# A change to a kernel

A Trainium2 kernel in Tile. Each change is traced through the code before it is run; then its result is given, and at the end why.

## The inputs

From the reference program:

~~~python
D_MODEL = 1024
BATCH = 1
SEQ = 256
DEPTH = 1
HEAD_DIM = 64
SB_HEADS = (D_MODEL // 2) // HEAD_DIM
DIFF_HEADS = (D_MODEL // 2) // (2 * HEAD_DIM)
SB_WIDTH = SB_HEADS * HEAD_DIM
DIFF_WIDTH = DIFF_HEADS * 2 * HEAD_DIM
MIX_WIDTH = SB_WIDTH + DIFF_WIDTH
IN_WIDTH = 3 * MIX_WIDTH
D_FF = -(-8 * D_MODEL // (3 * 256)) * 256
Q_BLOCK = 128
ROPE_THETA = 10000.0
NORM_EPS = 1e-6
SUBLN_EPS = 1e-5
DEPTH_2 = 2
N_Q_HEADS = 8
N_KV_HEADS = 2
Q_PER_KV = N_Q_HEADS // N_KV_HEADS
WINDOW = 128
ATTN_BLOCK = 128
ATTN_Q_WIDTH = N_Q_HEADS * HEAD_DIM
ATTN_KV_WIDTH = N_KV_HEADS * HEAD_DIM
N_RET_HEADS = 8
RET_KEY_DIM = 32
RET_VAL_DIM = 64
RET_CHUNK = 128
RET_QK_WIDTH = N_RET_HEADS * RET_KEY_DIM
RET_V_WIDTH = N_RET_HEADS * RET_VAL_DIM
D_FF_DENSE = 2816
N_EXPERTS = 8
TOP_K = 2
D_FF_EXPERT = 1408
N_DENSE_LAYERS = (DEPTH_2 + 1) // 2
N_MOE_LAYERS = DEPTH_2 // 2
IN_WIDTH_2 = sum(IN_SIZES)
DEEPNORM_ALPHA = (2 * DEPTH_2) ** 0.25
DEEPNORM_BETA = (8 * DEPTH_2) ** -0.25
def setup_inputs(seed=0):
    out = dict(first_inputs(seed))
    for name, value in second_inputs(seed + 1).items():
        if name != "x":
            out[name + "_2"] = value
    return out
def setup_inputs(seed=0):
    import zlib
    import numpy as np
    out = dict(_drawn_inputs(seed))
    spreads = {}
    factors = {'diff_q_norm_g': 4.317,
     'diff_k_norm_g': 5.42,
     'lambda_q1': 55.884,
     'lambda_k2': 2.822,
     'diff_subln_g': 4.792,
     'ffn_norm_g': 4.291,
     'ln_emb_g_2': 2.692,
     'ln_emb_b_2': 2.697,
     'b_gate_2': 52.355,
     'sink_logits_2': 61.75,
     'decay_fwd_2': 21.896,
     'decay_bwd_2': 22.016,
     'w_o_attn_2': 2.729,
     'router_b_2': 52.558}
    for name, (base, spread) in spreads.items():
        noise = np.random.default_rng([zlib.crc32(name.encode()), seed]).standard_normal(out[name].shape)
        drawn = base * np.exp(spread * noise) if base else spread * noise
        out[name] = jnp.asarray(drawn.astype(out[name].dtype))
    for name, factor in factors.items():
        out[name] = (out[name] * factor).astype(out[name].dtype)
    return out
~~~

## The kernel

This version passes the check below. Parts that the changes do not touch are left out, as marked.

~~~python
import math
from collections import deque
from itertools import cycle
from contextlib import ExitStack
import numpy as np
import concourse.bass as bass
import concourse.tile as tile
from concourse import mybir
from concourse._compat import with_exitstack
import concourse._compat as _compat
def _warn_once_fixed(msg, *args, **kwargs):
    kwargs.pop("level", None)
# ... lines 13 to 24 left out
P = 128
# ... lines 26 to 30 left out
NE = 8
NEG = -1.0e30
ALPHA = 4.0 ** 0.25
# ... lines 34 to 37 left out
PLACES = NE + 1 + MORE
KEEP = 3 * P
EXP_LN = "natural_log_exp_and_others"
YROW = [0] + [i * (P + 1) + 64 for i in range(1, NE)]
YROWS = YROW[-1] + P + 1
_C = {}
def _const_pack():
# ... lines 45 to 63 left out
    half = 32
    inv = (np.float32(10000.0) ** (-np.arange(half, dtype=np.float32) / np.float32(half))).astype(np.float32)
# ... lines 66 to 73 left out
    for n, a in cols.items():
# ... lines 75 to 77 left out
        arrs.append(a)
# ... lines 79 to 95 left out
class Weights:
    def __init__(self, b, plan):
        self.b, self.plan = b, plan
        self.pieces, self.where = [], []
        for i, (name, r0, kt, c0, n, perm, phase) in enumerate(plan or []):
            for k in range(0, kt, rows_of(n)):
                self.pieces.append((i, k, min(rows_of(n), kt - k), n, perm))
                self.where.append(phase)
# ... lines 104 to 108 left out
        self.raw, self.conv = {}, {}
# ... lines 110 to 113 left out
        self.arenas = [b.rawt]
        self.rp = 0, 0
        self.room = [max(1024, p[3]) for p in self.pieces]
        self.pos = {}
        self.at = 0
        self.dry = plan is None
        self.list = []
        self.ap = None
    def want(self, name, r0, kt, c0, n, perm=False):
        if self.dry:
            self.list.append((name, r0, kt, c0, n, perm, (self.b.nphase, self.b.extra, self.b.tail)))
            return [(min(rows_of(n), kt - k), Null(), Null()) for k in range(0, kt, rows_of(n))]
        out = []
        for k in range(0, kt, rows_of(n)):
# ... lines 128 to 131 left out
            h, l = self.conv.pop(self.used)
            out.append((kn, h, l))
# ... lines 134 to 137 left out
    def room_for(self):
        name, _, kt, _, n, _, _ = self.plan[self.nraw]
        m = kt * n if name[0][:3] == "moe" else 2048
        r, at = self.rp
        for _ in range(len(self.arenas) + 1):
            if at + m <= self.arenas[r].shape[-1]:
                break
            r, at = (r + 1) % len(self.arenas), 0
# ... lines 146 to 151 stand in the diff
        slot = self.room_for()
        self.rp = slot[0], slot[2]
        raw = self.arenas[slot[0]][:, slot[1]:slot[1] + kt * n].rearrange("p (k c) -> p k c", k=kt)
        w = self.ap(name)
        w = w[r0:r0 + kt * P, c0:c0 + n].rearrange("(k p) c -> p k c", p=P)
        step = 2 if i == 0 and len(self.plan) > 1 else kt
        for k in range(0, kt, step):
            self.b.nc.sync.dma_start(raw[:, k:k + step], w[:, k:k + step])
        self.raw[i] = raw, slot
        self.nraw += 1
    def convert(self):
# ... lines 163 to 166 left out
        src = self.raw[i][0][:, k:k + kn]
        if self.where[self.nconv] is None:
# ... lines 169 to 176 left out
        else:
            assert self.where[self.nconv] == self.b.nphase
            hi, lo = (self.b.tmp.tile([P, 2, 512], F32R, name="wx", tag="wx", bufs=2 * self.b.extra)
# ... lines 180 to 187 left out
        if perm:
            for j in range(kn):
                s = src[:, j].rearrange("p (g i d) -> p i g d", g=2, i=4)
                h, o = (v[:, j, :n].rearrange("p (i g d) -> p i g d", g=2, i=4) for v in (hi, lo))
                nc.scalar.activation(h, s, AF.Copy)
                nc.vector.tensor_sub(o, s, h)
        else:
            nc.scalar.activation(hi[:, :kn, :n], src, AF.Copy)
# ... lines 196 to 199 left out
        if not self.left[i]:
            self.raw.pop(i)
    def pump(self, first=False):
# ... lines 203 to 207 left out
        for _ in range(1 if self.nconv > self.used + 1 else 2):
# ... lines 209 to 212 left out
        while self.nraw < len(self.plan) and self.room_for():
            if self.b.place is None and isinstance(self.plan[self.nraw][0][1:][-1], str):
# ... lines 215 to 218 left out
        for _ in range(0 if self.dry else n):
            self.convert()
    def free(self):
        w = self.where[self.nconv]
        if w is not None and abs(w) != self.b.nphase:
# ... lines 224 to 226 left out
        if w is None:
# ... lines 228 to 232 left out
        at = self.at if self.at + m <= PIECES * 1024 else 0
        return at, at + m
    def clear(self, done):
        at, end = self.spot()
        return all(self.pos[i][1] <= at or self.pos[i][0] >= end
                   for i in range(done, self.nconv) if self.where[i] is None)
class Build:
    def __init__(self, tc, ctx, a, out, stop=None, start=None, plan=None):
        self.tc, self.nc, self.a, self.out = tc, tc.nc, a, out
        self.stop, self.start = stop, start
        pool = lambda name, bufs, **kw: ctx.enter_context(tc.tile_pool(name=name, bufs=bufs, **kw))
        self.const = pool("const", 1)
        self.rawt = pool("raw", 1).tile([P, RAW_BUFS * 2048], F32, name="raw")
# ... lines 246 to 254 left out
        self.W = Weights(self, plan)
        self.W.ap = self.weight
# ... lines 257 to 262 left out
    def weight(self, name):
        ap = self.a[name[0]]
        for i in name[1:]:
            if isinstance(i, str):
                if i not in self.regs:
                    t, j = self.place if i[0] == "p" else self.order, int(i[1:])
                    self.regs[i] = self.nc.sync.value_load(t[0:1, j:j + 1], min_val=0, max_val=NE - 1)
# ... lines 270 to 273 left out
    def phase(self, name, b4, b2, b1, extra=0, ahead=99, tail=0):
# ... lines 275 to 277 left out
        if self.tmp is not None:
            self.tmpcm.__exit__(None, None, None)
        self.tmpcm = self.tc.tile_pool(name=name, bufs=1, reuse_waits="tile")
        self.tmp = self.tmpcm.__enter__()
        self.nb = {"b4": b4, "b2": b2, "b1": b1}
    def spawn(self, g, delay=0):
        def late():
            for _ in range(delay):
                yield
            yield from g
        t = late()
        self.threads.append(t)
        return t
    def step(self):
        for t in list(self.threads):
            if next(t, "end") == "end":
# ... lines 294 to 314 left out
    def _b(self, shape, name, dt, tag, cap):
# ... lines 316 to 319 left out
        t = self.tmp.tile([P, cap], dt, name=name, tag=tag, bufs=self.nb[tag])
# ... lines 321 to 323 left out
    def b2(self, shape, name, dt=F32):
        return self._b(shape, name, dt, "b2", 512)
    def b1(self, shape, name, dt=F32):
        return self._b(shape, name, dt, "b1", 256)
    def vtile(self, name):
        return self.act.tile([P, D], F32, name=name, tag="vec", bufs=3)
# ... lines 330 to 335 left out
    def c(self, n, a=0, b=None):
# ... lines 337 to 339 left out
        return t[:, s + a:e if b is None else s + b]
    def xT_tiles(self, name="xT"):
        h = self.act.tile([P, KD, S], F32R, name=name + "h", tag="xTh", bufs=2)
        l = self.act.tile([P, KD, S], F32R, name=name + "l", tag="xTl", bufs=2)
        return h, l
    def nat_tiles(self, name):
        return [self.act.tile([P, D], F32, name=f"{name}{t}", tag="xnat", bufs=2) for t in range(2)]
# ... lines 347 to 357 left out
    def natural(self, name, c0, n, x, r0=0, kt=KD, k0=0, ps=None, start=True, stop=True, between=None,
                pieces=False, work=None):
        if ps is None:
# ... lines 361 to 421 left out
    def split(self, hi, lo, src, scale=None):
        nc = self.nc
        if scale is None:
            nc.scalar.activation(hi, src, AF.Copy)
            nc.vector.tensor_sub(lo, src, hi)
        else:
            nc.scalar.activation(hi, src, AF.Copy, scale=scale)
            nc.vector.scalar_tensor_tensor(lo, src, scale, hi, op0=OP.mult, op1=OP.subtract)
    def to_T(self, x, src, t, k0=0, nk=KD, scale=None, s0=0, late=None):
        ts = slice(t * P, (t + 1) * P)
        for g in range(0, nk, 4):
# ... lines 433 to 437 left out
            if late is None:
                self.split(hi, lo, ps, scale)
            else:
                self.nc.scalar.activation(hi, ps, AF.Copy)
                late.append(lambda a=(lo, ps, hi): self.nc.vector.tensor_sub(*a))
    def rstd(self, out, ms, eps, n=1):
        nc = self.nc
        nc.gpsimd.tensor_scalar(out, ms, eps, None, op0=OP.add)
        nc.gpsimd.tensor_tensor(out, out, self.mhalf[:, :n], op=OP.pow)
    def vec(self, src, name="vec", eng=None):
        t = self.vtile(name)
        (eng or self.nc.gpsimd).dma_start(t, src[None, :].to_broadcast([P, D]))
        return t
    def bcast(self, src, n, name):
        t = self.small.tile([P, n], F32, name=name, bufs=2)
        self.nc.gpsimd.dma_start(t, src[None, :].to_broadcast([P, n]))
        return t
    def rms_half(self, st, x, hf, dve=False):
        if hf == 0:
            st["ms"] = self.small.tile([P, 2], F32, name="ms")
            st["h"] = self.vtile("h")
        sl = slice(hf * 512, (hf + 1) * 512)
        if dve:
            self.nc.vector.scalar_tensor_tensor(st["h"][:, sl], x[:, sl], 1.0 / 1024.0, x[:, sl], op0=OP.mult,
                                                op1=OP.mult, accum_out=st["ms"][:, hf:hf + 1])
        else:
            self.nc.scalar.activation(st["h"][:, sl], x[:, sl], AF.Square, scale=1.0 / 32.0,
                                      accum_out=st["ms"][:, hf:hf + 1])
    def rms_apply(self, st, x, g):
        nc = self.nc
        ms, h = st["ms"], st["h"]
        rs = self.small.tile([P, 1], F32, name="rs")
        nc.gpsimd.tensor_scalar(rs, ms[:, 0:1], ms[:, 1:2], 1e-6, op0=OP.add, op1=OP.add)
        nc.gpsimd.tensor_tensor(rs, rs, self.mhalf[:, :1], op=OP.pow)
        for i in range(2):
            sl = slice(i * 512, (i + 1) * 512)
            nc.vector.scalar_tensor_tensor(h[:, sl], x[:, sl], rs, g[i] if isinstance(g, list) else g[:, sl],
                                           op0=OP.mult, op1=OP.mult)
        return h
    def ln_half(self, st, x, hf):
        if hf == 0:
            st["st"] = self.small.tile([P, 2, 6], F32, name="lnst")
        self.nc.vector.bn_stats(st["st"][:, hf], x[:, hf * 512:(hf + 1) * 512])
    def ln_stats(self, st):
        mv = self.small.tile([P, 2], F32, name="lnmv")
        self.nc.vector.bn_aggr(mv, st["st"])
        rs = self.small.tile([P, 1], F32, name="rs")
        self.rstd(rs, mv[:, 1:2], 1e-5)
        return mv, rs
    def ln_apply(self, st, x, g, b, o=None, store=None):
        nc = self.nc
        mv, rs = st["mv"] if "mv" in st else self.ln_stats(st)
        o = x if o is None else o
        for i in range(2):
            sl = slice(i * 512, (i + 1) * 512)
            nc.vector.scalar_tensor_tensor(o[:, sl], x[:, sl], mv[:, 0:1], g[:, sl], op0=OP.subtract, op1=OP.mult)
            nc.vector.scalar_tensor_tensor(o[:, sl], o[:, sl], rs, b[:, sl], op0=OP.mult, op1=OP.add)
            if store:
                store(sl, o[:, sl])
    def residual(self, x, scale, ln):
        vecs, st = [], [{}, {}]
        def finish(t, hf=None, ps=None):
            if t is None:
                if ln:
                    vecs.extend(self.vec(v) for v in ln)
                return
            if hf is None:
                if ln:
                    self.ln_apply(st[t], x[t], *vecs)
                return
            sl = slice(hf * 512, (hf + 1) * 512)
            if scale == 1.0:
                self.nc.vector.tensor_add(x[t][:, sl], x[t][:, sl], ps)
            else:
                self.nc.vector.scalar_tensor_tensor(x[t][:, sl], x[t][:, sl], scale, ps, op0=OP.mult, op1=OP.add)
            if ln:
                self.ln_half(st[t], x[t], hf)
        return finish
    def transition(self, gen, acc, finish, T):
        W = self.W
        for t, hf in gen:
            late = []
# ... lines 520 to 531 left out
        W.budget = 0 if T else None
    def setup(self):
# ... lines 534 to 537 left out
        for hf in range(2):
            sl = slice(hf * 512, (hf + 1) * 512)
# ... lines 540 to 586 left out
        for hf in range(2):
# ... lines 588 to 596 left out
    def swiglu_dense(self, xT, T, w1, w3, w2, finish, nextT):
# ... lines 598 to 605 left out
        acc = hT = None
        chunks = [(0, 512), (512, 512), (1024, 256)] + [(c, 512) for c in range(1280, DFF, 512)]
        for i, (c0, n) in enumerate(chunks):
# ... lines 609 to 621 left out
            if i:
# ... lines 623 to 625 left out
                if acc is None:
                    acc = self.accs()
# ... lines 628 to 667 left out
    def block1(self):
# ... lines 669 to 680 left out
        for t in range(2):
            st = {}
# ... lines 683 to 697 left out
        self.W.budget = 0
# ... lines 699 to 727 left out
        acc = self.accs()
        for _ in self.down(wo, acc, 0, 512, [v[:, 0:4] for v in mixT], True, False):
# ... lines 730 to 732 left out
        st, h2 = [{}, {}], {}
        xT2 = self.xT_tiles()
        def finish(t, hf=None, ps=None):
            if hf is None:
                h2[t] = self.rms_apply(st[t], x[t], g2)
                return
            sl = slice(hf * 512, (hf + 1) * 512)
            nc.vector.tensor_add(x[t][:, sl], x[t][:, sl], ps)
            self.rms_half(st[t], x[t], hf)
# ... lines 742 to 753 left out
        def T(t, late=None):
# ... lines 755 to 763 left out
        nc.scalar.activation(sq, ps, AF.Square, scale=0.125)
# ... lines 765 to 800 left out
        nc.scalar.activation(ab, ab, AF.Exp, scale=-1.0)
# ... lines 802 to 828 left out
        for _ in range(3 * t):
# ... lines 830 to 881 left out
        nc.scalar.activation(sq, o, AF.Square, scale=128.0 ** -0.5)
# ... lines 883 to 892 left out
    def log_sigmoid(self, x, shape, name):
# ... lines 894 to 896 left out
        nc.scalar.activation(e, e, AF.Exp, scale=-1.0)
# ... lines 898 to 901 left out
    def decays(self, l):
        lgs = []
        for nm in ("decay_bwd_2", "decay_fwd_2"):
# ... lines 905 to 907 left out
            lgs.append(lg)
            yield
        self.lgs = lgs
    def mixer(self, l, xT, T, finish, nextT):
# ... lines 912 to 917 left out
        tD = self.spawn(self.decays(l), 1)
# ... lines 919 to 923 left out
        for t in range(2):
            pv = ps[t].rearrange("p (h d) -> p h d", h=8)
            mu = self.small.tile([P, 8], F32, name="rvmu")
            nc.vector.tensor_reduce(mu, pv, axis=AX.X, op=OP.add)
# ... lines 928 to 930 left out
            rv.append(v)
# ... lines 932 to 934 left out
        for j in range(2):
            sl = slice(2 * j, 2 * j + 2)
            self.split(aq[0][up, sl], aq[2][up, sl], ps[j][up], 0.125)
            self.split(aq[2][dn, sl], aq[1][dn, sl], ps[j][dn], 0.125)
# ... lines 939 to 950 left out
        tw = [self.spawn(self.windowed(t, aq, ak, sink, yT), 1 + 2 * t) for t in range(2)]
# ... lines 952 to 956 left out
        nc.scalar.activation(self.av, tp, AF.Copy)
# ... lines 958 to 972 left out
        def ret_gate(i):
            d = "fb"[i]
            ps = self.natural(w, 1792 + 512 * i, 512, xT)
            for t in range(2):
                sg[d, t] = self.b2([512], "sg" + d)
                nc.scalar.activation(sg[d, t], ps[t], AF.Copy)
# ... lines 979 to 981 left out
        tr = self.spawn(self.retention(tD, rq, rk, rv, sg, yT), 1)
# ... lines 983 to 991 left out
        def gated(j, name, y):
            nc.scalar.activation(gate[j], gate[j], AF.Tanh, scale=0.5)
            ps = self.transposed((name, l), j % 2 * 512, 512, y, kt=4)
            for i in range(2):
                g = gate[j][:, 2 * i:2 * i + 2]
                nc.vector.scalar_tensor_tensor(g, g, 1.0, ps[i], op0=OP.add, op1=OP.mult)
        merge_gate(2)
        for hf in range(2):
# ... lines 1000 to 1003 left out
        for hf in range(2):
# ... lines 1005 to 1007 left out
            for i in range(2):
                nc.vector.tensor_add(cut(gate[hf], i), cut(gate[hf], i), cut(gate[2 + hf], i))
                nc.scalar.activation(cut(hi, i), cut(gate[hf], i), AF.Copy, scale=0.5)
# ... lines 1011 to 1013 left out
        acc = self.accs()
        for _ in self.down(("w_out_2", l), acc, 0, 512, [v[:, 0:4] for v in mT], True, False):
            pass
        finish(None)
        self.transition(self.down(("w_out_2", l), acc, 512, 512, [v[:, 4:8] for v in mT], False, True),
                        acc, finish, nextT)
    def beside(self, dst, src):
        self.nc.sync.dma_start(dst.bitcast(F32), src.bitcast(F32))
    def pairs(self, ps, scale, twice):
        nc = self.nc
        hi = self.b4([4, S], "rp", F32R)
        lo = self.b4([4, S], "rp", F32R) if twice else self.b2([2, S], "rp", F32R)
        hi, lo = ([v[:, 2 * i:2 * i + 2] for i in range(n)] for v, n in ((hi, 2), (lo, 1 + twice)))
        nc.scalar.activation(hi[0], ps, AF.Copy, scale=scale)
        nc.scalar.activation(hi[1], hi[0], AF.Copy)
        nc.vector.scalar_tensor_tensor(lo[0], ps, scale, hi[0], op0=OP.mult, op1=OP.subtract)
# ... lines 1030 to 1039 left out
    def windowed(self, t, aq, ak, sink, yT):
# ... lines 1041 to 1046 left out
        for g in range(2):
            e.append(self.b4([4, S], "we"))
            for i0 in range(0, 4, 2):
# ... lines 1050 to 1053 left out
                for i in range(2):
                    slope = 2.0 ** (-8.0 * (4 * g + i0 + i + 1) / 8.0)
                    nc.vector.scalar_tensor_tensor(e[g][:, i0 + i], dist, -slope, s[:, i],
                                                   op0=OP.mult, op1=OP.add)
# ... lines 1058 to 1090 left out
        for i in range(4):
# ... lines 1092 to 1097 left out
            nc.scalar.activation(pT, tp, AF.Copy)
# ... lines 1099 to 1105 left out
    def retention(self, tD, rq, rk, rv, sg, yT):
# ... lines 1107 to 1111 left out
        for hg in range(2):
# ... lines 1113 to 1124 left out
            for h4 in range(4):
# ... lines 1126 to 1128 left out
                for i, d in enumerate("bf"):
                    nc.scalar.activation(T[:, i], self.c("dist_" + d), AF.Exp, scale=self.lgs[i][:, h:h + 1])
# ... lines 1131 to 1146 left out
            tails.append(self.spawn(self.ret_tail(hg, y, sg, yT), 1))
        while any(t in self.threads for t in tails):
            yield
    def ret_tail(self, hg, y, sg, yT):
        nc = self.nc
        ns = []
        for t in range(2):
            sq = self.b2([8, 64], "rsq")
            yv = y[t].rearrange("p a b d -> p (a b) d")
            nc.scalar.activation(sq, yv, AF.Square, scale=0.125)
            ms = self.small.tile([P, 8], F32, name="rms_")
            nc.vector.tensor_reduce(ms, sq, axis=AX.X, op=OP.add)
            rs = self.small.tile([P, 8], F32, name="rrs")
            self.rstd(rs, ms, 1e-5, 8)
            ns.append((yv, rs))
# ... lines 1162 to 1171 left out
        sl = slice(hg * 256, (hg + 1) * 256)
        for t in range(2):
            nf = ns[t].rearrange("p (a b) d -> p a (b d)", a=2)
            for i, d in enumerate("fb"):
                nc.vector.tensor_mul(nf[:, i], nf[:, i], sg[d, t][:, sl])
            res.append(self.b1([256], "rres"))
# ... lines 1178 to 1183 left out
    def route_setup(self):
        nc, a = self.nc, self.a
        rw, self.rw = (self.small.tile([P, KD, n * NE], d, name="rw", tag=f"rw{n}", bufs=1)
                       for n, d in ((1, F32), (2, F32R)))
        nc.gpsimd.dma_start(rw, a["router_w_2"][0].rearrange("(k p) e -> p k e", p=P))
        self.split(self.rw[:, :, :NE], self.rw[:, :, NE:], rw)
        self.W.wide[("moe_w1_2", 0, 0), 0] = self.rw
        self.rb = self.bcast(a["router_b_2"][0], NE, "rb")
        r = self.small.tile([P, 33, NE], F32, name="route", bufs=1)
# ... lines 1193 to 1197 left out
    def route_top(self, t, ps):
        nc = self.nc
        iota8 = self.c("iota")[:, :NE]
        lg, v, fx, o1, o2, e = (self.rt[:, 6 + 6 * t + i] for i in range(6))
        nc.scalar.activation(lg, ps, AF.Copy)
# ... lines 1203 to 1212 left out
    def route_gate(self, t):
        nc = self.nc
        v, o1, o2, e = self.top[t]
        nc.scalar.activation(e[:, 1:2], e[:, 0:1], AF.Tanh, scale=0.5)
        for i, o in ((0, o1), (1, o2)):
            nc.gpsimd.tensor_scalar(e[:, 2 + i:3 + i], e[:, 1:2], i - 0.5, 0.5, op0=OP.mult, op1=OP.add)
            nc.gpsimd.tensor_scalar(o, o, e[:, 2 + i:3 + i], None, op0=OP.mult)
        nc.gpsimd.tensor_add(self.gate[:, t], o1, o2)
    def route_rank(self):
# ... lines 1222 to 1224 left out
        rp = self.bank([3, NE], "rk")
        k = dict(skip_group_check=True)
        before, ones = self.c("before"), self.c("ones")
        mm(rp[:, 0], before, sel[:, 0], start=True, stop=True, **k)
        mm(rp[:, 1], ones, sel[:, 0], start=False, stop=False, **k)
        mm(rp[:, 1], before, sel[:, 1], start=False, stop=True, **k)
        mm(rp[:, 2], ones, sel[:, 0], start=False, stop=False, **k)
        mm(rp[:, 2], ones, sel[:, 1], start=False, stop=True, **k)
        nc.vector.scalar_tensor_tensor(self.rank, rp[:, 0:2], 1.0, sel, op0=OP.add, op1=OP.mult)
        nc.vector.tensor_scalar(self.rank, self.rank, -1.0, None, op0=OP.add)
        nc.vector.tensor_copy(self.rt[:, 18], rp[:, 2])
    def route_places(self):
        nc = self.nc
        gp = nc.gpsimd
        iota8 = self.c("iota")[:, :NE]
        keep = lambda shape, name, dt=F32: self.small.tile(shape, dt, name=name, bufs=1)
        key, ks = self.rt[:, 19], self.rt[:, 20]
# ... lines 1242 to 1247 stand in the diff
        self.place = keep([P, NE], "place", I32)
        gp.tensor_copy(self.place, io)
        yield
        pf = self.rt[:, 21]
        gp.tensor_copy(pf, io)
        src = self.rt[:, 28:33]
        gp.tensor_copy(src[:, 0:4], self.rt[:, 0:4])
        gp.tensor_copy(src[:, 4], self.rt[:, 18])
        oh = keep([P, NE, NE], "oh")
        rows = lambda v: v[:, None].to_broadcast([P, NE, NE])
        nc.vector.tensor_tensor(oh, rows(iota8), pf[:, :, None].to_broadcast([P, NE, NE]), op=OP.is_equal)
# ... lines 1259 to 1264 left out
        for t in range(2):
            gp.tensor_scalar(pg[:, 5 + t], self.c("ones")[:, :PLACES], tok, float(t * P), op0=OP.mult, op1=OP.add)
        tmp = keep([P, NE, NE], "ptmp")
        for i in range(5):
            gp.tensor_mul(tmp, oh, rows(src[:, i]))
            nc.vector.tensor_reduce(pg[:, i, :NE], tmp, axis=AX.X, op=OP.add)
            yield
# ... lines 1272 to 1278 stand in the diff
        self.yrow = keep([P, 2, 2], "yrow", I32)
        for t in range(2):
            v, has = keep([P, NE], f"yv{t}"), keep([P, NE], f"yhas{t}")
            gp.tensor_scalar(v, self.prank[:, t, :NE], float(P), None, op0=OP.min)
            gp.tensor_scalar(v[:, 0:1], self.prank[:, t, 0:1], float(P + 64), None, op0=OP.min)
            gp.tensor_scalar(has, self.prank[:, t, :NE], 0.0, None, op0=OP.is_ge)
            gp.tensor_add(v, v, base)
            gp.tensor_mul(v, v, has)
            nc.vector.max(has, v)
            yield
            gp.tensor_scalar(self.yrow[:, t], has[:, 0:2], -1.0, None, op0=OP.add)
# ... lines 1290 to 1292 left out
        gp.tensor_sub(left, pg[:, 4, :NE], room)
        gp.tensor_scalar(left, left, 8.0, 7.0, op0=OP.mult, op1=OP.add)
        gp.tensor_sub(left, left, iota8)
        nc.vector.max(ks, left)
        io = keep([P, NE], "io2", mybir.dt.uint32)
# ... lines 1298 to 1302 left out
        nc.vector.tensor_reduce(no, ks, axis=AX.X, op=OP.add)
        self.order = keep([P, MORE + 1], "order", I32)
        gp.tensor_copy(self.order[:, MORE:], no)
        of = keep([P, MORE], "of")
        for i in range(2):
            gp.tensor_copy(src[:, i], pg[:, i, :NE])
            gp.tensor_sub(src[:, 2 + i], pg[:, 2 + i, :NE], room)
        gp.tensor_copy(src[:, 4], pf)
        for r in range(MORE):
            yield
            gp.tensor_scalar(left, iota8, o[:, r:r + 1], None, op0=OP.is_equal)
            gp.tensor_mul(tmp[:, 0:5], src, left[:, None].to_broadcast([P, 5, NE]))
            nc.vector.tensor_reduce(pg[:, 0:4, NE + 1 + r], tmp[:, 0:4], axis=AX.X, op=OP.add)
            nc.vector.tensor_reduce(of[:, r:r + 1], tmp[:, 4], axis=AX.X, op=OP.add)
        gp.tensor_copy(self.order[:, :MORE], of)
    def slots(self, rank, half=False):
        Pm = self.b1([2, P], "Pm")
        for t in range(2):
            self.nc.gpsimd.tensor_scalar(Pm[:, t], self.iota64 if half else self.c("iota"), rank[t], None,
                                         op0=OP.is_equal)
        return Pm
    def gather(self, x, rank, gate, out, half=False, Pm=None):
        nc = self.nc
        mm = nc.tensor.matmul
        first = Pm is not None
        if not first:
            Pm = self.slots(rank, half)
            yield
            yield
        xh, xl = self.xslot(), None if half else self.xslot()
        w = 64 if half else P
        for k0 in range(0, KD, 4):
# ... lines 1335 to 1342 left out
            self.split(xh[:, ks, :w], xh[:, ks, 64:] if half else xl[:, ks], ps)
            yield
        PT = self.b1([S], "PT", F32R)
        g = self.small.tile([P, 1], F32, name="gslot", bufs=3)
        out.append(((xh, xl), PT, g, half))
# ... lines 1348 to 1356 left out
        nc.scalar.activation(PT, tp.rearrange("p a b -> p (a b)"), AF.Copy)
    def fetch(self, j, out, slot, half=False, back=False):
        nc = self.nc
        mm = nc.tensor.matmul
        Pm = self.slots([self.prank[:, t, j:j + 1] for t in range(2)], half)
# ... lines 1362 to 1367 left out
        if back:
            PT = self.tmp.tile([P, S], F32R, name="PTb", tag="PTb", bufs=2)
# ... lines 1370 to 1373 left out
        g = self.small.tile([P, 1], F32, name="gback" if back else "gslot", bufs=2 if back else 3)
        ix = self.small.tile([P, 1], I32, name="islot", bufs=2)
        nc.vector.tensor_copy(ix, gp[:, 1:2])
        nc.vector.tensor_copy(g, gp[:, 0:1])
        if back:
            nc.scalar.activation(PT, tp.rearrange("p a b -> p (a b)"), AF.Copy)
        w = 64 if half else P
# ... lines 1381 to 1383 left out
        for _ in range(10):
            yield
        xh, xl = slot(), None if half else slot()
        for k0 in range(0, KD, 4):
# ... lines 1388 to 1392 left out
            self.split(xh[:, ks, :w], xh[:, ks, 64:] if half else xl[:, ks], ps)
        out.append(((xh, xl), PT, g, half))
    def rows_at(self, ix):
        return ix if self.W.dry else bass.IndirectOffsetOnAxis(ap=ix, axis=0)
    def mm_block(self, out, x, wh, wl, start, stop):
        if x[1] is None:
# ... lines 1399 to 1402 left out
    def turned(self, half, h, n, out):
        nc = self.nc
        nk = n // P
        if half:
# ... lines 1407 to 1418 left out
            out.extend((t[:, k].rearrange("p a b -> p (a b)"), None) for k in range(nk))
# ... lines 1420 to 1426 left out
        out.extend((th[:, k], tl[:, k]) for k in range(nk))
    def evict(self, half, p, r, m):
        r.append(self.b2([m], "sg"))
        self.nc.scalar.activation(r[0], p, AF.Copy if half else AF.Silu)
    def evict2(self, half, p, r, m):
        if half:
            r.append(self.b2([m], "su"))
            self.nc.scalar.activation(r[1], p, AF.Copy)
        else:
            self.nc.vector.tensor_mul(r[0], p, r[0])
    def back(self, half, g, p, r0, hf):
        nc = self.nc
        sl = slice(hf * 512, (hf + 1) * 512)
        y = self.b2([512], "y")
        nc.scalar.activation(y, p, AF.Copy, scale=g)
        if half:
            nc.scalar.dma_start(self.yd[r0:r0 + 64, sl], y[:64])
            nc.gpsimd.dma_start(self.yd[r0:r0 + 64, sl], y[64:], accum_op=OP.add)
        else:
            nc.scalar.dma_start(self.yd[r0:r0 + P, sl], y)
# ... lines 1447 to 1452 left out
    def whole(self, W, blk, w1, w3, w2, r0, fill, hT0=None):
        x, _, gate, half = blk
        c0 = FFE % 512 if hT0 else 0
        cols = [(c, min(512, FFE - c)) for c in range(c0, FFE, 512)]
        rate = 0.1 if half else 0.0
        def behind():
# ... lines 1459 to 1463 left out
            fill(rate)
        def rows(w, ps):
            for k in range(KD):
                (_, wh, wl), = W.want(w, k * P, 1, c0, FFE - c0)
                for p, (c, m) in zip(ps, cols):
                    self.mm_block(p, [v if v is None else v[:, k] for v in x], wh[:, 0, c - c0:c - c0 + m],
# ... lines 1470 to 1473 left out
        fill(1)
        h = [[] for _ in cols]
        for p, r, (_, m) in zip(ps, h, cols):
            self.evict(half, p, r, m)
        hT = []
        if hT0:
            th = hT0()
            hT = [tuple(v[:, k] for v in th) for k in range(c0 // P)]
        ps = [self.bank([m], "u") for _, m in cols]
# ... lines 1483 to 1489 stand in the diff
            for hf in range(2):
                sl = slice(hf * 512, (hf + 1) * 512)
                self.mm_block(acc[hf], hT[k], wh[:, 0, sl], wl[:, 0, sl], k == 0, k == FFE // P - 1)
            behind()
        self.pending.extend(lambda hf=hf: self.back(half, gate, acc[hf], r0, hf) for hf in range(2))
    def beside_experts(self, W, blks, w1, w3, w2, ys):
        cols = [(c, min(512, FFE - c)) for c in range(0, FFE, 512)]
        hT = [[] for _ in blks]
        def up(w, name, c, m):
            ps = [self.bank([m], name) for _ in blks]
            for k in range(0, KD, 2):
                (_, wh, wl), = W.want(w, k * P, 2, c, m)
                for (x, *_), p in zip(blks, ps):
                    for j in range(2):
                        self.mm_block(p, [v if v is None else v[:, k + j] for v in x], wh[:, j], wl[:, j],
                                      k + j == 0, k + j == KD - 1)
                W.done()
# ... lines 1507 to 1514 stand in the diff
            ys[-1][i] = yh, yl
        for c, m in cols:
            ps = yield from up(w1, "g", c, m)
            h = [[] for _ in blks]
            for (_, _, _, half), p, r in zip(blks, ps, h):
                self.evict(half, p, r, m)
            ps = yield from up(w3, "u", c, m)
            for blk, p, r, t in zip(blks, ps, h, hT):
# ... lines 1523 to 1526 left out
        for hf in range(2):
            acc = [self.bank([512], "eacc") for _ in blks]
            ys.append([None] * len(blks))
            def down(i, k, piece):
                kn, wh, wl = piece
                for j in range(kn):
                    self.mm_block(acc[i], hT[i][k + j], wh[:, j], wl[:, j], k + j == 0, k + j == n - 1)
# ... lines 1534 to 1536 left out
                for i in range(len(blks)):
                    down(i, k, piece)
                W.done()
                self.tick(0)
                yield
            if not hf:
                for i in range(len(blks)):
                    parts(acc[i], i)
# ... lines 1545 to 1554 stand in the diff
        nc = self.nc
        nb = len(blks)
        n = FFE % 512
        chunks = [(0, n)] + [(c, 512) for c in range(n, FFE, 512)]
        if not hT0:
            chunks = [(c, min(512, FFE - c)) for c in range(0, FFE, 512)]
        hT = []
        def mm(out, x, wh, wl, start, stop):
            if x[1] is None:
# ... lines 1564 to 1567 left out
        def up(w, c0, n, name, then=None):
            ps = [self.bank([n], name) for _ in blks]
            k0 = 0
            for g in range(0, KD, 4):
                for kn, wh, wl in W.want(w, g * P, 4, c0, n):
                    for i, (x, _, _, _) in enumerate(blks):
                        for k in range(kn):
                            kk = k0 + k
                            mm(ps[i], [v if v is None else v[:, kk] for v in x], wh[:, k], wl[:, k],
# ... lines 1577 to 1585 left out
        def turn(n):
            nk = n // P
            out = []
            for i in range(nb):
                if blks[i][3]:
# ... lines 1591 to 1600 left out
                    out.append([(t[:, k].rearrange("p a b -> p (a b)"), None) for k in range(nk)])
# ... lines 1602 to 1607 left out
                out.append([(th[:, k], tl[:, k]) for k in range(nk)])
            hT.append(out)
        def down(acc, hf, j):
# ... lines 1611 to 1613 left out
            if hf and j == len(chunks) - 1:
                for i in range(nb):
                    for p, (kn, wh, wl) in enumerate(ps_):
                        for k in range(kn):
                            kk = 2 * p + k
                            mm(acc[i], hT[j][i][kk], wh[:, k], wl[:, k], False, kk == n // P - 1)
# ... lines 1620 to 1623 left out
                    rows(acc, i)
                self.tick(kn / 4)
                return
            for kn, wh, wl in ps_:
                for i in range(nb):
                    for k in range(kn):
                        kk = c0 // P + k0 + k
                        mm(acc[i], hT[j][i][k0 + k], wh[:, k], wl[:, k], kk == 0, kk == FFE // P - 1)
                k0 += kn
                W.done()
                if j == len(chunks) - 1 and k0 == n // P:
                    for i in range(nb):
                        rows(acc, i)
                self.tick(nb * kn / 4)
        def rows(acc, i):
            yh, yl = self.b2([512], "yh", F32R), self.b2([512], "yl", F32R)
            g = blks[i][2]
            nc.scalar.activation(yh, acc[i], AF.Copy, scale=g)
            nc.vector.scalar_tensor_tensor(yl, acc[i], g, yh, op0=OP.mult, op1=OP.subtract)
            ys.append((yh, yl))
        h = None
        for j, (c0, n) in enumerate(chunks):
# ... lines 1646 to 1648 left out
            for v, blk in zip(up(w1, c0, n, "g"), blks):
                s.append([self.b2([n], "sg")])
                nc.scalar.activation(s[-1][0], v, AF.Copy if blk[3] else AF.Silu)
            if h:
                turn(chunks[j - 1][1])
            elif hT0:
                hT.append([[tuple(v[:, k] for v in p) for k in range(chunks[0][1] // P)] for p in [hT0()]])
# ... lines 1656 to 1658 left out
            def mul(ps):
                for v, r, blk in zip(ps, h, blks):
                    if blk[3]:
                        r.append(self.b2([n], "su"))
                        nc.scalar.activation(r[1], v, AF.Copy)
# ... lines 1664 to 1666 left out
        ys = []
        for hf in range(2):
            acc = [self.bank([512], "eacc") for _ in blks]
            for j in range(len(chunks)):
                down(acc, hf, j)
                if hf == 0 and j == 0:
                    turn(n)
                if hf == 1 and j == 0:
                    yield ys
        yield ys
    def combine(self, t, hf, blks, ys, comb, first, last):
        if first:
            comb[t][hf] = self.bank([512], "comb")
        for i, (_, PT, _, _) in enumerate(blks):
            for j, part in enumerate(ys[i]):
                self.nc.tensor.matmul(comb[t][hf], PT[:, t * P:(t + 1) * P], part,
                                      start=(first and i == 0 and j == 0),
                                      stop=(last and i == len(blks) - 1 and j == 1), skip_group_check=True)
    def moe(self, x, xT, T):
        nc, a = self.nc, self.a
        self.phase("moe", 0, 22, 5)
        self.W.arenas.append(self.cpack[:, :2048])
        names = ("moe_w1_2", "moe_w3_2", "moe_w2_2")
        columns = lambda v, j: [v[:, t, j:j + 1] for t in range(2)]
        order = [4, 1, 5, 2, 6, 3]
        self.iota64, self.ident2 = (self.tmp.tile([P, n], F32, name="half", tag=f"half{n}", bufs=1)
                                    for n in (P, 64))
        for i in range(2):
            nc.gpsimd.tensor_copy(self.iota64[:, i * 64:(i + 1) * 64], self.c("iota")[:, :64])
# ... lines 1696 to 1701 stand in the diff
        def route():
            self.route_rank()
            Pm.append(self.slots(columns(self.rank, 0)))
            for t in range(2):
                self.route_gate(t)
            self.W.budget = None
            yield
            self.spawn(self.route_places())
            yield from self.gather(x, None, columns(self.gate, 0), got, Pm=Pm[0])
# ... lines 1711 to 1714 left out
                nc.gpsimd.dma_start(self.xd[t * P:(t + 1) * P], x[t])
        n0 = FFE % 512
        g = [self.bank([n0 + NE], "nat") for _ in range(2)]
        self.natural((names[0], 0, 0), 0, n0, xT, ps=g, between=between)
        self.route_top(1, g[1][:, n0:])
        self.spawn(route())
        hs = [self.b2([n0], "sg") for _ in range(2)]
        for t in range(2):
# ... lines 1723 to 1729 stand in the diff
        for t in range(2):
            nc.vector.tensor_mul(hs[t], u[t], hs[t])
        def hT0():
            n = n0 // P
            hT = (self.b2([n, P], "hTh", F32R), self.b2([n, P], "hTl", F32R))
            ps = self.bank([n, P], "hg")
            for k in range(n):
                for t in range(2):
# ... lines 1738 to 1741 left out
        blk = {0: got[0]}
        comb, st = [[None, None], [None, None]], [{}, {}]
        halves = [(t, hf) for t in range(2) for hf in range(2)]
        def add(t, hf):
            sl = slice(hf * 512, (hf + 1) * 512)
            nc.vector.tensor_add(x2[t][:, sl], x2[t][:, sl], comb[t][hf])
        def late(js, got, slot, delay=0):
            while not self.placed:
                yield
            for _ in range(delay):
                yield
            gens = [self.fetch(j, got, slot, half=3 <= j <= NE, back=j in (0, NE)) for j in js]
            while gens:
                gens = [v for v in gens if next(v, "end") != "end"]
                yield
# ... lines 1757 to 1763 stand in the diff
            if v == "hold":
                hold.append(1)
            return v != "end"
        def fill(n):
            if not side and mine and tb not in self.threads:
                side.append(self.beside_experts(self.W, mine, *[(n, 0, "p0") for n in names], ys))
            credit[0] = min(credit[0] + n, 2.0)
            while side and not hold and credit[0] >= 1:
# ... lines 1772 to 1780 stand in the diff
            if i + 1 < len(order):
                tg = self.spawn(late(order[i + 1:i + 2], gots[i + 1], self.xslot))
            self.whole(self.W, gots[i][0], *[(n, 0, f"p{j}") for n in names], YROW[j], fill)
        while not hold:
            if self.pending:
                self.pending.popleft()()
# ... lines 1787 to 1793 stand in the diff
            for i in range(2):
                nc.gpsimd.indirect_dma_start(
                    out=(x2, outs)[i][t], out_offset=None, in_=self.yd[:, :],
                    in_offset=self.rows_at(self.yrow[:, t, i:i + 1]),
                    **({} if i else {"compute_op": OP.add}))
        def first_half():
            for hf in range(2):
                sl = slice(hf * 512, (hf + 1) * 512)
                for t in range(2):
                    nc.vector.tensor_add(x2[t][:, sl], x2[t][:, sl], outs[t][:, sl])
            for t in range(2):
                add(t, 0)
                self.ln_half(st[t], x2[t], 0)
        n = 0
        while beside():
            n += 1
            if n == 8:
                for t in range(2):
# ... lines 1812 to 1831 stand in the diff
                    j = NE + 1 + r
                    for _ in self.gather(x, columns(self.prank, j), columns(self.pgate, j), got):
# ... lines 1834 to 1849 stand in the diff
        x = self.x
        ln = lambda n, l: [a[f"{n}_{v}_2"][l] for v in "gb"]
        if self.start:
            self.nextx(x)
            if self.start == "b1":
                vecs = [self.vec(a[f"ln_emb_{v}_2"]) for v in "gb"]
                for t in range(2):
                    st = {}
                    for i in range(2):
                        self.ln_half(st, x[t], i)
                    self.ln_apply(st, x[t], *vecs)
            self.nextT(0)
        for l in range(2):
# ... lines 1863 to 1865 left out
            else:
# ... lines 1867 to 1869 left out
                self.mixer(l, xT, T, self.residual(x, ALPHA, ln("ln1", l)), None if stop else self.nextT)
# ... lines 1871 to 1873 left out
            if l == 0:
                stop = self.stop == f"out{l}"
                self.nextx(x)
                self.swiglu_dense(xT, T, ("ffn_w1_2", 0), ("ffn_w3_2", 0), ("ffn_w2_2", 0),
                                  self.residual(x, ALPHA, ln("ln2", l)), None if stop else self.nextT)
# ... lines 1879 to 1884 left out
    def store(self):
        for t in range(2 if self.x else 0):
            for hf in range(2):
                sl = slice(hf * 512, (hf + 1) * 512)
                self.nc.sync.dma_start(self.out[0, t * P:(t + 1) * P, sl], self.x[t][:, sl])
        self.tmpcm.__exit__(None, None, None)
    def run(self):
# ... lines 1892 to 1906 left out
def weight_plan(**kw):
    n = Null()
    b = Build(n, n, n, n, **kw)
    b.run()
    return b.W.list
@with_exitstack
def program(ctx, tc, a, out, **kw):
    Build(tc, ctx, a, out, plan=weight_plan(**kw), **kw).run()
# ... lines 1915 to 1933 left out
~~~

## The check

Each version is built for the chip and then run in the instruction-level simulator with its race detector on. The run must end, and the outputs must be finite and agree with the reference within bounds. A version can fail by a data race, a semaphore race, a deadlock, NaN or inf, wrong values, a read of memory that it has not written, or a refusal by the build. The simulator fills memory that was never written with NaN and refuses most reads of bytes that still belong to an earlier tile. Tile gives a tile its slot at its first write; tiles of one tag take their slots in the order in which the code first writes them, while other ready work may be reordered; a deadlock over slots is found when the kernel is built.

## Change 1, to the kernel above

~~~diff
--- before.py
+++ after.py
@@ -146,6 +146,10 @@
         if any(v[0] == r and v[1] < at + m and at < v[2] for _, v in self.raw.values()):
             return None
         return r, at, at + m
+    def drop(self):
+        self.arenas.pop()
+        if self.rp[0] == len(self.arenas):
+            self.rp = 0, 0
     def load(self):
         i = self.nraw
         name, r0, kt, c0, n, _, _ = self.plan[i]
@@ -1242,6 +1246,8 @@
         gp.tensor_scalar(key, self.rt[:, 18], 8.0, 7.0, op0=OP.mult, op1=OP.add)
         gp.tensor_sub(key, key, iota8)
         gp.memset(key[:, 0:1], -1.0)
+        for _ in range(2):
+            yield
         nc.vector.max(ks, key)
         io = keep([P, NE], "io", mybir.dt.uint32)
         nc.vector.max_index(io, ks, key)
@@ -1272,7 +1278,8 @@
         gp.tensor_copy(pg[:, 0:2, NE], pg[:, 0:2, 0])
         gp.tensor_scalar(pg[:, 2:4, NE], pg[:, 2:4, 0], -128.0, None, op0=OP.add)
         self.placed = True
-        yield
+        for _ in range(60):
+            yield
         base = keep([P, NE], "ybase")
         gp.tensor_scalar(base, iota8, float(P + 1), 65.0, op0=OP.mult, op1=OP.add)
         gp.memset(base[:, 0:1], 1.0)
@@ -1483,7 +1490,7 @@
         rows(w3, ps)
         fill(1)
         for _ in self.turns(blk, ps, h, [m for _, m in cols], hT):
-            fill(0.45)
+            fill(0.5 if half else 0.3)
         acc = [self.bank([512], "eacc") for _ in range(2)]
         for k in range(FFE // P):
             (_, wh, wl), = W.want(w2, k * P, 1, 0, D)
@@ -1507,8 +1514,11 @@
                 self.tick(0)
                 yield
             return ps
-        def parts(p, i):
-            yh, yl = self.b2([512], "yh", F32R), self.b2([512], "yl", F32R)
+        def parts(p, i, home=None):
+            if home is None:
+                yh, yl = self.b2([512], "yh", F32R), self.b2([512], "yl", F32R)
+            else:
+                yh, yl = home[:, i, 0], home[:, i, 1]
             g = blks[i][2]
             self.nc.scalar.activation(yh, p, AF.Copy, scale=g)
             self.nc.vector.scalar_tensor_tensor(yl, p, g, yh, op0=OP.mult, op1=OP.subtract)
@@ -1545,10 +1555,11 @@
                 yield
         ks = range(last, n, 2)
         ps = [W.want(w2, k * P, min(2, n - k), 512, 512)[0] for k in ks]
+        home = self.act.tile([P, 2, 2, 512], F32R, name="yend", tag="xTl", bufs=2)
         for i in reversed(range(len(blks))):
             for k, piece in zip(ks, ps):
                 down(i, k, piece)
-            parts(acc[i], i)
+            parts(acc[i], i, home)
             yield
         W.done(len(ps))
     def expert(self, W, blks, w1, w3, w2, hT0=None, todo=()):
@@ -1696,6 +1707,7 @@
         nc.gpsimd.tensor_add(self.ident2, self.ident[:, :64], self.ident[:, 64:])
         xs = [v[:, :, i * P:(i + 1) * P] for v in self.xT_tiles("xg") for i in range(2)]
         xs += [self.tmp.tile([P, KD, P], F32R, name="xs", tag=f"xs{i}", bufs=1) for i in range(2)]
+        late_xs = cycle(xs[4:])
         xs, big = cycle(xs[:3]), cycle(xs[3:])
         self.xslot = lambda: next(xs)
         got, Pm = [], []
@@ -1723,7 +1735,7 @@
             nc.scalar.activation(hs[t], g[t][:, :n0], AF.Silu)
         u = self.natural((names[1], 0, 0), 0, n0, xT, work=0.5)
         raw = [self.act.tile([P, 2048], F32, name="rawt", tag=tag, bufs=2) for tag in ("xTh", "xTl")]
-        self.W.arenas.append(raw[0])
+        self.W.arenas.extend(raw)
         x2 = [raw[1][:, t * D:(t + 1) * D] for t in range(2)]
         while not got:
             self.tick()
@@ -1757,7 +1769,7 @@
         gots = [[] for _ in order]
         mine, ys = [], []
         tg = self.spawn(late(order[:1], gots[0], self.xslot))
-        tb = self.spawn(late([0, NE], mine, lambda: next(big), 8))
+        tb = self.spawn(late([0, NE], mine, lambda: next(big), 16))
         side, credit, hold = [], [0.0], []
         def beside():
             v = next(side[0], "end")
@@ -1772,9 +1784,13 @@
                 credit[0] -= 1
                 beside()
         self.whole(self.W, blk[0], *[(n, 0, 0) for n in names], YROW[NE - 1], fill, hT0=hT0)
-        for t in range(2):
-            nc.scalar.activation(x2[t], x[t], AF.Copy, scale=ALPHA)
         for i, j in enumerate(order):
+            if i == len(order) - 2:
+                self.W.drop()
+            if i == len(order) - 1:
+                for t in range(2):
+                    nc.scalar.activation(x2[t], x[t], AF.Copy, scale=ALPHA)
+                g, b = (self.vec(a[f"ln2_{v}_2"][1]) for v in "gb")
             while tg in self.threads:
                 self.tick(0)
                 self.step()
@@ -1787,7 +1803,6 @@
             beside()
         while self.pending:
             self.pending.popleft()()
-        g, b = (self.vec(a[f"ln2_{v}_2"][1]) for v in "gb")
         out = self.act.tile([P, 2048], F32, name="ln", tag="xTh", bufs=2)
         outs = [out[:, t * D:(t + 1) * D] for t in range(2)]
         for t in range(2):
@@ -1812,20 +1827,9 @@
                     self.combine(t, 0, mine, ys[0], comb, True, True)
             if n == 11:
                 first_half()
-        for t in range(2):
-            self.combine(t, 1, mine, ys[1], comb, True, True)
-            add(t, 1)
-            self.ln_half(st[t], x2[t], 1)
-        def finish():
-            for t in range(2):
-                st[t]["mv"] = self.ln_stats(st[t])
-            for t in range(2):
-                self.ln_apply(st[t], x2[t], g, b, outs[t],
-                              lambda sl, v: nc.sync.dma_start(self.out[0, t * P:(t + 1) * P, sl], v))
-        finish()
         if not self.W.dry:
             nover = nc.values_load(self.order[0:1, MORE:MORE + 1], min_val=0, max_val=MORE)
-            self.xslot = lambda: next(big)
+            self.xslot = lambda: next(late_xs)
             def further(r):
                 with self.tc.If(nover > r):
                     got = []
@@ -1834,16 +1838,24 @@
                         pass
                     run = self.expert(Immediate(self), got, *[(n, 0, f"o{r}") for n in names])
                     for _ in range(3):
-                        ys = next(run)
+                        more = next(run)
                     for t, hf in halves:
-                        self.combine(t, hf, got, ys[hf:hf + 1], comb, True, True)
+                        self.combine(t, hf, got, more[hf:hf + 1], comb, True, True)
                         add(t, hf)
-                        nc.vector.bn_stats(st[t]["st"][:, hf], x2[t][:, hf * 512:(hf + 1) * 512])
+                        if hf == 0:
+                            nc.vector.bn_stats(st[t]["st"][:, 0], x2[t][:, :512])
                     if r + 1 < MORE:
                         further(r + 1)
-                    if r == 0:
-                        finish()
             further(0)
+        for t in range(2):
+            self.combine(t, 1, mine, ys[1], comb, True, True)
+            add(t, 1)
+            self.ln_half(st[t], x2[t], 1)
+        for t in range(2):
+            st[t]["mv"] = self.ln_stats(st[t])
+        for t in range(2):
+            self.ln_apply(st[t], x2[t], g, b, outs[t],
+                          lambda sl, v: nc.sync.dma_start(self.out[0, t * P:(t + 1) * P, sl], v))
         self.x = None
     def block2(self):
         nc, a = self.nc, self.a
~~~

### Trace

**Step 1. Inventory, in the diff's order.**
- `Weights.drop`: pops the last staging arena and resets `rp` if it pointed there.
- `route_places`: two extra yields before `nc.vector.max(ks, key)`, and sixty instead of one after `self.placed = True`.
- `whole`: side-work rate 0.45 becomes 0.5 or 0.3.
- `beside_experts`: the second half's `yh, yl` go to a new `act` tile `yend`, tag `xTl`, bufs 2, instead of `b2`.
- `moe`: `late_xs = cycle(xs[4:])`; both `raw` tiles become arenas, and `x2` is a view of `raw[1]`; the `tb` delay is 16; the `x2` write, the `g, b` load and the drop move into the order loop.
- Tail: `further` runs before the second-half combine; `ys` there becomes `more`; one final normalization follows the `If`.

**Step 2. Can a weight parked in `raw[1]` be overwritten by `x2` before it is converted?**
Arenas are `rawt`, `cpack[:, :2048]`, `raw[0]` and `raw[1]`, indices 0 to 3. `order` has six entries, so `drop` runs at i = 4 and `activation(x2[t], x[t], ...)` at i = 5. At the drop, pieces already loaded may still sit in index 3. Between the two points comes `whole` for i = 4: eight `w1` rows, eight `w3` rows and `FFE // P` = 11 `w2` rows, hence 27 wants, plus side wants. Conversion follows plan order. A 2048-column arena holds one 1408-column piece or two 1024-column ones, so the last three arenas hold at most about six, plus those in `rawt`. `RAW_BUFS` is left out, but more than twenty prefetched pieces would need a very large `rawt`. All index-3 pieces are therefore converted, in code order, before `x2` is written, and Tile orders that write after those reads.

**Step 3. Is `rp` legal after the pop?**
The length goes from 4 to 3. If `rp[0]` is 3, the test `self.rp[0] == len(self.arenas)` resets it to 0. If it is 0, 1 or 2 it stays valid. Old entries in `self.raw` carrying index 3 are only compared with `v[0] == r`. In the dry build the list also has four elements, so `pop` succeeds. No later load can reach `raw[1]`.

**Step 4. Slots of tag `xTl`.**
The tiles are `xT`'s low part, `xg`'s low part (`xs[2]`, `xs[3]`), `raw[1]` and `yend`. The initial gather takes `xs[0]` and `xs[1]`, both in `xg`'s high part. A weight load may now write `raw[1]` before `xs[2]` is first written, giving the order `xT`, `raw[1]`, `xg`, `yend` over two slots. `raw[1]` needs a tile older than `xT` to be gone, or `xT` itself; `xg` then waits for the other. The reads of `xT` by the two `natural` calls are written before either, so this wait ends.

`yend` needs `xg` or `raw[1]` released. `raw[1]` lives as `x2` to the end, so the question is whether `xg` is dead. Walking the slots: order 4 takes `xs[2]`; 1 takes `xs[0], xs[1]`; 5 takes `xs[2]`; 2 takes `xs[0], xs[1]`; 6 takes `xs[2]`; 3 takes `xs[0]`. `mine` takes `xs[3], xs[4]` for place 0 and `xs[5]` for the half block. The `x` operands of `mine` are read only in `up`, before `home` is made. `while not hold` is placed after all `whole` calls, and `fill` stops at hold; the hold line itself is left out, but the printed loop requires it before the generator ends. Slots come from a free pool on release, so `yend` takes `xg`'s slot without waiting for `raw[1]`.

**Step 5. Does anything touch `xg`'s low part after `yend` is written?**
The old `big` would have handed out `xs[3]` inside `further`. The new line `self.xslot = lambda: next(late_xs)` gives only `xs[4]` and `xs[5]`, which belong to `tmp`. A full gather takes exactly two. Their earlier contents, the `mine` blocks, have been consumed, and each round's matmuls precede the next gather in code.

**Step 6. `yend` itself.**
Its shape `[P, 2, 2, 512]` is 2048 four-byte words, equal to `[P, 8, 256]`; the tag does not grow. `home[:, i, 0]` and `home[:, i, 1]` are 512 contiguous columns for i = 1 then 0, so all four rows are written. ScalarE writes one, VectorE the other from one PSUM input and one SBUF input; both are legal. `combine` reads them through `ys[1]` after the `If`. `PTb` has its own tag with two buffers, which `further` does not use, so the late matmuls find their stationary operands.

**Step 7. Are `yrow` and `order` made in time?**
After `placed`, about sixty-two yields lead to the complete `yrow`, then `MORE` + 1 more to `order`. Six foreground fetches each yield 15 times, ten of them in `for _ in range(10): yield`, plus `late`'s closing yield, and each is waited for: roughly 96 steps. `tick`'s body is left out, yet the supply appears well above the need. `place` is only two steps later, and loading stops at the first routed expert's piece while `self.b.place is None`.

**Step 8. Arithmetic of the tail.**
`first_half` adds `outs` over both halves and finishes half 0 with `ln_half(st[t], x2[t], 0)`. With overflow, `further` adds both halves and recomputes stats 0. After the `If`, `add(t, 1)` adds the `mine` part and `ln_half(..., 1)` makes stats 1. With no overflow, stats 0 are from `first_half`. Both paths give complete statistics before `ln_stats`; additions commute. The name `more` leaves the outer `ys` intact, and old `finish` calls have no wait of their own to lose.

**Step 9. Moved operands.**
`x2` is written at i = 5, before the accumulating indirect DMA and before any `add`. `g` rebinds a name whose PSUM use in `hs` is over; the `vec` tag has three buffers, two are held, and no printed later line takes a third.

**Step 10. Does the new interleaving overfill `b2`?**
There are 22 buffers. A foreground expert holds about 7, the side experts about 9 for `hT` plus 4 for `ys[0]`, and a `y` one more: near 21. Some allocations in `turned` and `turns` are left out, so this is an estimate. The second-half parts have left `b2`, which lowers the tail's demand. The 16-step delay shifts the `Pm` overlap among five `b1` buffers.

**Step 11. Weighing.**
No fault was followed to a failure. The riskiest new access is the write of `yend` into the slot of `xg`; it is closed by `late_xs = cycle(xs[4:])` with `next(late_xs)`. The second, `x2` over a weight arena, is closed by `drop` one whole expert earlier. The remaining risk is a slot deadlock from changed interleaving through unprinted allocations. The forecast is a pass.

Verdict before the run: it passes the check (chance of passing: 80 in 100).

### Result

The version passed the check. It also gave the right result on a Trainium2 chip.

## Why change 1 passed

A near version deadlocked:

~~~text
DeadlockException: Deadlock detected!
Tile sg_11778 (needed by I-11698, BassTileConditionalBlock from kernel.py::1829) is waiting for a slot of tag 'b2' of pool 'moe' (bufs=22); only 4 of that tag's slots are held (by yh_11667, yh_11680, yl_11668, yl_11681), but this control-flow block can't start until as many are free as its body uses.
If the tiles on a line above must be live at the same time, raise bufs= for their tag or give some of them another tag.
  line 1937, in kernel: with tile.TileContext(nc) as tc:
~~~

From that version to this one:

~~~diff
--- before.py
+++ after.py
@@ -1515,6 +1515,9 @@
                 yield
             return ps
-        def parts(p, i):
-            yh, yl = self.b2([512], "yh", F32R), self.b2([512], "yl", F32R)
+        def parts(p, i, home=None):
+            if home is None:
+                yh, yl = self.b2([512], "yh", F32R), self.b2([512], "yl", F32R)
+            else:
+                yh, yl = home[:, i, 0], home[:, i, 1]
             g = blks[i][2]
             self.nc.scalar.activation(yh, p, AF.Copy, scale=g)
@@ -1553,8 +1556,9 @@
         ks = range(last, n, 2)
         ps = [W.want(w2, k * P, min(2, n - k), 512, 512)[0] for k in ks]
+        home = self.act.tile([P, 2, 2, 512], F32R, name="yend", tag="xTl", bufs=2)
         for i in reversed(range(len(blks))):
             for k, piece in zip(ks, ps):
                 down(i, k, piece)
-            parts(acc[i], i)
+            parts(acc[i], i, home)
             yield
         W.done(len(ps))
@@ -1704,4 +1708,5 @@
         xs = [v[:, :, i * P:(i + 1) * P] for v in self.xT_tiles("xg") for i in range(2)]
         xs += [self.tmp.tile([P, KD, P], F32R, name="xs", tag=f"xs{i}", bufs=1) for i in range(2)]
+        late_xs = cycle(xs[4:])
         xs, big = cycle(xs[:3]), cycle(xs[3:])
         self.xslot = lambda: next(xs)
@@ -1825,5 +1830,5 @@
         if not self.W.dry:
             nover = nc.values_load(self.order[0:1, MORE:MORE + 1], min_val=0, max_val=MORE)
-            self.xslot = lambda: next(big)
+            self.xslot = lambda: next(late_xs)
             def further(r):
                 with self.tc.If(nover > r):
~~~

The weak place is the `tc.If` in `further`. This version moves the `combine` that reads `ys[1]` to after `further(0)`, so the second-half `yh` and `yl` of both blocks stay live across that block.

In the near version those four tiles came from `self.b2`. Its message lists exactly them, `yh_11667, yl_11668, yh_11680, yl_11681`, as the only held slots of tag `b2` (bufs=22). What decides here is, as the message puts it, that this control-flow block can't start until as many of the tag's slots are free as its body uses. Eighteen were free and that was too few. The holders are released only after the block, so neither side could move.

`parts(acc[i], i, home)` puts those values into `yend`, a tile of tag `xTl` in the `act` pool, so none of the four listed tiles takes a `b2` slot at the block.

That tag has two buffers. With `raw[1]` live as `x2`, `yend` needs the slot of the low half of `xg`, which holds `xs[2]` and `xs[3]`. After `mine` took `xs[3], xs[4], xs[5]`, `next(big)` would hand `xs[3]` to the body's gather. `late_xs = cycle(xs[4:])` supplies `xs[4]` and `xs[5]` instead. `yend` with `big` kept was not run.

The trace in hindsight. Steps 4 to 6 carried the forecast: the `xTl` slots, `late_xs`, and the layout of `yend`. 

The trace missed why `yend` exists. Step 10 says only that the second-half parts "have left `b2`, which lowers the tail's demand", and never asks how many `b2` slots must be free for the `If` to start; step 11 does not rank this risk.

Steps 2, 7 and 10 lean on left-out lines (`RAW_BUFS`, the body of `tick`, `turned` and `turns`). The pass settles those doubts for this build: no slot deadlock, and `yrow` and `order` ready in time. It does not confirm the estimate of "near 21".

To carry over. When a read is moved past a Tile `If`, count the tiles it keeps live in each tag the body uses and check that enough slots are still free for the `If` to start. If they move to another tag, check that the body no longer touches the tile whose slot they take.
